# A change to a kernel

A Trainium2 kernel in raw Bass. Each change is traced through the code before it is run; then its result is given, and at the end why.

## The inputs

From the reference program:

~~~python
D_MODEL = 1024
BATCH = 1
SEQ = 256
DEPTH = 2
N_MIXERS = 2
HEAD_DIM = 128
GDN_HEADS = D_MODEL // HEAD_DIM
GDN_CONV = 4
GDN_CHUNK = 64
NSA_Q_HEADS = D_MODEL // HEAD_DIM
NSA_KV_HEADS = NSA_Q_HEADS // 4
CMP_LEN = 32
CMP_STRIDE = 16
SLC_BLOCK = 64
SLC_TOPK = 16
WINDOW = 512
NSA_Q_BLOCK = 64
MEM_TOKENS = 256
MEM_HEADS = 4
NUM_BUCKETS = 32
MAX_DISTANCE = 128
D_FF = ((8 * D_MODEL // 3 + 255) // 256) * 256
FFN_CONV = 3
MEM_WIDTH = MEM_HEADS * HEAD_DIM
MIX_WIDTH = D_MODEL + MEM_WIDTH
GDN_COLS = 4 * GDN_HEADS * HEAD_DIM + 2 * GDN_HEADS
NSA_KV_WIDTH = NSA_KV_HEADS * HEAD_DIM
NSA_COLS = NSA_Q_HEADS * HEAD_DIM + 6 * NSA_KV_WIDTH + 3 * NSA_Q_HEADS
N_GDN = (DEPTH + 1) // 2
N_NSA = DEPTH // 2
EPS = 1e-6
GRID_W = 64
CTX_LEN = 256
HEAD_DIM_2 = 64
ATTN_WIDTH = D_MODEL // 2
N_Q_HEADS = ATTN_WIDTH // HEAD_DIM_2
N_KV_HEADS = 2
Q_GROUP = N_Q_HEADS // N_KV_HEADS
KV_WIDTH = N_KV_HEADS * HEAD_DIM_2
ATTN_SCALE = HEAD_DIM_2 ** -0.5
Q_BLOCK = 128
N_MOD = 9
def setup_inputs(seed=0):
    out = dict(first_inputs(seed))
    for name, value in second_inputs(seed + 1).items():
        if name != "x":
            out[name + "_2"] = value
    return out
def setup_inputs(seed=0):
    import zlib
    import numpy as np
    out = dict(_drawn_inputs(seed))
    spreads = {}
    factors = {'norm_mix_w': 3.047,
     'norm_ffn_w': 2.767,
     'mem_norm_w': 8.0,
     'gdn_norm_w': 4.857,
     'nsa_cmp_pos_k': 8.0,
     'nsa_cmp_pos_v': 10.825,
     'ffn_conv_b': 4.04,
     'ctx_2': 5.216,
     'b_mod_2': 3.765,
     'qk_norm_g_2': 8.0,
     'pool_scale_2': 5.241,
     'v_norm_g_2': 5.536,
     'b_sp_2': 5.444,
     'rel_bias': 2.908}
    for name, (base, spread) in spreads.items():
        noise = np.random.default_rng([zlib.crc32(name.encode()), seed]).standard_normal(out[name].shape)
        drawn = base * np.exp(spread * noise) if base else spread * noise
        out[name] = __import__('jax').numpy.asarray(drawn.astype(out[name].dtype))
    for name, factor in factors.items():
        out[name] = (out[name] * factor).astype(out[name].dtype)
    return out
~~~

## The kernel

This version passes the check below. Parts that the changes do not touch are left out, as marked.

~~~python
import math
from dataclasses import dataclass
import numpy as np
import concourse.bass as bass
from concourse import mybir
F32 = mybir.dt.float32
F32R = mybir.dt.float32r
BF16 = mybir.dt.bfloat16
ALU = mybir.AluOpType
ACT = mybir.ActivationFunctionType
AX_X = mybir.AxisListType.X
P = 128
S = 256
D = 1024
DK = D // P
TT2 = S // P
NH = 8
C = 64
NC4 = S // C
F = 2816
FB = F // P
MEMH = 4
NCMP = (S - 32) // 16 + 1
NMOD = 9 * DK
# ... lines 25 to 33 left out
def columns(parts):
    at, out = 0, {}
# ... lines 36 to 46 left out
CST, NCST = columns([
    ("ident", P), ("ones", P), ("tri", P), ("half", P), ("neg", P), ("before", P), ("flip", P),
    ("levels", 6 * P), ("rope", P), ("cos", S), ("sin", S), ("count", 4 * S),
    ("pick", 31), ("pick_half", 30)])
STREAM = [("mem_kv0", 4), ("gdn_in", 18), ("out0", 6), ("ffn0", 33),
          ("mem_kv1", 4), ("nsa_in", 12), ("cmp_k", 2), ("cmp_v", 2), ("out1", 6), ("ffn1", 33),
          ("ffn2c", 33), ("ffn2", 33), ("in_ac", 2), ("in_a", 6), ("out_a", 4), ("ffn3", 33),
          ("ffn4", 33), ("in_c", 8), ("out_c", 4), ("ffn5", 33)]
NSLOT = sum(n for _, n in STREAM)
# ... lines 56 to 62 stand in the diff
FFN = numbered("ffn0 ffn1 ffn2c ffn2 ffn3 ffn4 ffn5")
CONV = {"ffn0": 0, "ffn1": 1}
COPIED = columns([("mem_kv0", 4), ("gdn_z", 6), ("mem_kv1", 4), ("nsa_in", 12), ("in_ac", 2), ("in_a", 6),
                  ("in_c", 8)])[0]
MIXED = columns([("out0", 6), ("out1", 6), ("out_a", 4), ("out_c", 4)])[0]
TWO = numbered("mem_kv0 mem_kv1 in_ac")
HEADS = columns([("qk", 4), ("o", 2), ("qk2", 2)])[0]
HEAD = numbered("qk o qk2")
UNITS = columns([("gated", 2), ("sparse", 10), ("latent", 4)])[0]
# ... lines 72 to 79 left out
VECTORS = {"ffn0": Vectors(40, 0, "c_ctx", 0), "ffn1": Vectors(40, 0, "c", 40), "ffn2c": Vectors(40, 40, "c", 80),
           "ffn2": Vectors(40, 80, "c", 120), "ffn3": Vectors(24, 120, "c", 160)}
def up_slot(name, j):
    base = SLOTS[name][0]
# ... lines 84 to 86 left out
class Memory:
    def __init__(self, nc, src, y, scratch):
        self.src, self.y, self.scratch = src, y, scratch
# ... lines 90 to 100 left out
        self.PROJ = sbuf("PROJ", [36, S])
        self.MIX = sbuf("MIX", [12, S])
        self.KV = sbuf("KV", [DK, S])
        at_areas = nc.sbuf_base
        self.AR = [sbuf(f"AR{n}", [2048]) for n in range(5)]
        self.STATE = sbuf("STATE", [NH, P])
        self.VNEW = sbuf("VNEW", [NH, P])
# ... lines 108 to 113 left out
        self.RINV = sbuf("RINV", [S])
        self.RINV2 = sbuf("RINV2", [S])
# ... lines 116 to 121 left out
        self.XH = over("XH", [12, S], F32R, at_areas)
        self.XL = over("XL", [12, S], F32R, at_areas + 12 * S * 4)
# ... lines 124 to 128 left out
        self.ACC = nc.alloc_psum_tensor("ACC", [P, 4, 512], F32)
        self.WRK = nc.alloc_psum_tensor("WRK", [P, 4, 512], F32)
        self.ident, self.ones = self.c("ident"), self.c("ones")
        self.H = self.AR[3][:, :].rearrange("p (k t) -> p k t", t=S)
        self.squares = self.AR[4][:, :].rearrange("p (k t) -> p k t", t=S)
        self.HID = self.AR[3][:, 0:4 * S].rearrange("p (j t) -> p j t", t=S)
        self.COND = {"c": self.VNEW[:, :, :].rearrange("p h d -> p (h d)"),
                     "c_ctx": self.STATE[:, :, :].rearrange("p h d -> p (h d)")}
    def v(self, name, k=0, n=None):
        a, b = VEC[name]
        return self.vec[:, a + k:(a + k + n if n else b)]
# ... lines 140 to 147 left out
    def half_gate(self, layer, part, which):
        at = 360 + 8 * (4 if which == "c_ctx" else layer + part)
        return self.tiny[:, at:at + DK]
    def shift(self, layer, part, which):
        at = part * DK if which == "c_ctx" else layer * NMOD + part * DK
        return (self.modc if which == "c_ctx" else self.mods)[:, at:at + DK]
class Signals:
    def __init__(self, nc):
        new = nc.alloc_semaphore
        self.loaded = {name: new("loaded_" + name) for name in (
            "side0", "side1", "side2", "side3", "vec", "first_cst", "x", "cst", "small", "rows", "tab", "onehot", "c", "c_ctx", "ctx",
            "w_sp", "bsp", "table")}
# ... lines 160 to 164 left out
        self.rooted, self.normed = new("inverse_root"), new("block_normed")
        self.xhigh, self.xlow = new("x_high"), new("x_low")
        self.copied = new("slot_copied")
        self.sums, self.added = new("down_sums_ready"), new("sums_added")
        self.mix_high, self.mix_low = new("mix_high"), new("mix_low")
        self.tapped, self.convolved = new("gate_tapped"), new("gate_convolved")
        self.gated, self.valued = new("gate_through_silu"), new("gate_by_value")
# ... lines 172 to 199 left out
        self.cmp_silu, self.cmp_turned, self.cmp_hidden = new("compressed_silu"), new("compressed_turned"), new("compressed_hidden")
        self.cmp, self.cmp_out = new("compressed"), new("compressed_copied")
        self.vt, self.vt_out = new("values_turned"), new("values_turned_copied")
        self.cs, self.cs_diff, self.cs_exp, self.cs_prob = new("cmp_scores"), new("cmp_scores_less_max"), new("cmp_exp"), new("cmp_weights")
# ... lines 204 to 210 stand in the diff
    def __init__(self, sem):
        self.sem, self.n = sem, 0
    def up(self):
        self.n += 1
        return self.sem, 1
    def now(self):
        return self.sem, self.n
def heads(ap, h=NH):
    return ap.rearrange("p (h i) -> p h i", h=h)
# ... lines 220 to 223 left out
def flat(ps, a, b):
    return ps[:, a:b, :].rearrange("p b c -> p (b c)")
def head_cols(a):
    return [slice(a * 1024 + h * P, a * 1024 + (h + 1) * P) for h in range(NH)]
class GatedDelta:
    def __init__(self, m):
        t = m.tiny
        two = lambda at: t[:, at:at + 16].rearrange("p (t h) -> p t h", t=2)
# ... lines 232 to 250 left out
        self.vtok = m.MIX[:, 8:12, :].rearrange("p b t -> p (b t)").rearrange("p (m h d) -> p m h d", m=TT2, h=MEMH)
# ... lines 252 to 290 left out
        self.vtok = m.AR[2][:, 0:1024].rearrange("p (m j d) -> p m j d", m=TT2, j=4)
# ... lines 292 to 314 left out
class Latent:
# ... lines 316 to 327 left out
        self.vtok = m.AR[2][:, 0:512].rearrange("p (k d) -> p k d", k=4)
        self.PTs = m.PROJ[:, 14:30, :].rearrange("p b t -> p (b t)").rearrange("p (h k q) -> p h k q", h=4, k=4)
        self.units = [self.unit(m, g, a) for g in range(2) for a in range(TT2)]
    def unit(self, m, g, a):
        space = m.ACC if a == 0 else m.WRK
        return Unit(space=space, view=space[:, :, :], prob=heads(m.AR[0 if a == 0 else 3][:, :], 4),
                    stats=m.tiny[:, 336 + 8 * a:344 + 8 * a], scale=C ** -0.5, gate=None,
                    turned=self.PTs[:, :, :, a * P:(a + 1) * P], group=g, half=a)
    def part(self, g, h):
        at = ((g * 4 + h) % 2) * C
# ... lines 338 to 345 stand in the diff
    ident, ones = m.ident, m.ones
    def mm(out, lhsT, rhs, start=True, stop=True, **kw):
        return te.matmul(out, lhsT, rhs, start=start, stop=stop, **kw)
# ... lines 349 to 353 left out
    def add_square(norm, k):
        if norm in PAIRED:
# ... lines 356 to 358 left out
        else:
            te.wait_ge(s.squared, 8 * NORM[norm] + k + 1)
        last = mm(m.WRK[:, 3, 0:S], ones, m.squares[:, k, :], k == (norm in PAIRED), k == DK - 1)
        if k == DK - 1:
            last.then_inc(s.summed, 1)
    def sum_of_squares(norm):
        for k in range(DK):
            add_square(norm, k)
    def project(slots, bank_free, parts, beside={}, blocks=lambda u: (0, 1), release=False):
        def tile(u, b, k, start):
            return mm3(m.WRK[:, u % 3, b * S:(b + 1) * S], slots[u], b * DK + k, m.XH[:, k, :], m.XL[:, k, :],
                       start, k == DK - 1, skip_group_check=True)
        def beside_slot(u):
            if u in beside:
                beside[u]()
        together = parts and not release
        if together:
            for u in range(2):
                te.wait_ge(s.split, slots[u] + 1)
            for k in range(DK):
                te.wait_ge(s.xlow, 8 * PARTS[parts] + k + 1)
                for u in range(2):
                    for b in range(2):
                        last = tile(u, b, k, k == 0 and b == 0)
                    if k == DK - 1:
                        last.then_inc(s.used, 1)
            for u in range(2):
                beside_slot(u)
        for u in range(2 if together else 0, len(slots)):
            free = bank_free(u)
            if free:
                te.wait_ge(*free)
            te.wait_ge(s.split, slots[u] + 1)
            for b in blocks(u):
                for k in range(DK):
                    if parts and u == 0 and b == 0:
                        te.wait_ge(s.xlow, 8 * PARTS[parts] + k + 1)
                    last = tile(u, b, k, k == 0)
                    if release and u == len(slots) - 1 and b == 1 and k < DK - 1:
                        last.then_inc(s.x_read, 1)
            last.then_inc(s.used, 1)
            beside_slot(u)
    def copied(name):
        return lambda u: (s.copied, COPIED[name][0] + u - 2) if u >= 3 else None
# ... lines 403 to 406 left out
        for kk in range(2):
# ... lines 408 to 410 left out
    def last_down(n, source, norm):
        for c in range(DK):
            for kk in range(2):
                last = mm3(m.sum_of(c), n, kk * DK + c, *source(kk), False, True, skip_group_check=True)
            if c % 2 and c < DK - 1:
                last.then_inc(s.sums, 1)
            elif c == DK - 1:
                last.then_inc(s.used, 1)
            if norm and c >= 3:
                add_square(norm, c - 3)
# ... lines 421 to 433 stand in the diff
                last_down(n, source, norm)
    def feed_forward(name, parts, after=None, early=None, beside=None, norm=None):
        base = FB * FFN[name]
        def up_tile(j, b, k, start):
            n = up_slot(name, j)
            return mm3(m.WRK[:, j % 4, b * S:(b + 1) * S], n, b * DK + k, m.XH[:, k, :], m.XL[:, k, :],
# ... lines 440 to 450 left out
        def up(j):
            if j >= 4:
                te.wait_ge(s.hid_low, base + j - 3)
            te.wait_ge(s.split, up_slot(name, j) + 1)
            for b in range(2):
                for k in range(DK):
                    last = up_tile(j, b, k, k == 0)
            last.then_inc(s.used, 1)
# ... lines 459 to 482 left out
    def head_norm(name, pieces, half):
        base, n = HEADS[name][0], 4 * pieces
        sums = m.WRK[0:16, 3, 0:S]
# ... lines 486 to 507 left out
    def attend(units, use, scores, values):
        base = UNITS[use][0]
        for n in range(len(units) + 2):
# ... lines 511 to 516 left out
            if 1 <= n <= len(units):
# ... lines 518 to 520 left out
                for h in range(u.count):
                    for kt in range(kts):
                        at = h * kts + kt
# ... lines 524 to 536 left out
    def gated_delta_mixer():
# ... lines 538 to 562 left out
        for a in range(TT2):
            tok = slice(a * P, (a + 1) * P)
# ... lines 565 to 591 left out
        for a in range(TT2):
            tok = slice(a * P, (a + 1) * P)
# ... lines 594 to 609 left out
        for n in range(NC4):
# ... lines 611 to 613 left out
            at = [slice(a * 1024 + h * P + r * C, a * 1024 + h * P + (r + 1) * C) for h in range(NH)]
# ... lines 615 to 646 left out
    def sparse_mixer():
# ... lines 648 to 656 left out
        for n, slots in enumerate((SLOTS["cmp_k"], SLOTS["cmp_v"])):
            te.wait_ge(s.window_low, n + 1)
            for half, slot in enumerate(slots):
                te.wait_ge(s.split, slot + 1)
                high, low = m.parts(slot)
                for l in range(16):
                    at = slice((half * 16 + l) * 30, (half * 16 + l) * 30 + 30)
# ... lines 664 to 725 left out
    def latent_mixer():
        w = Latent(m)
        project(SLOTS["in_ac"], copied("in_ac"), "hc", {0: lambda: sum_of_squares("attn")}, release=True)
        te.wait_ge(s.copied, COPIED["in_ac"][1])
        project(SLOTS["in_a"], copied("in_a"), "attn", blocks=lambda u: (0, 1) if u < 5 else (0,))
        te.wait_ge(s.copied, COPIED["in_a"][1])
# ... lines 732 to 758 left out
        te.wait_ge(s.pooled, 1)
        for g in range(4):
            last = mm(m.WRK[:, 2 + g // 2, (g % 2) * S:(g % 2 + 1) * S], m.s("pool_w")[:, g * P:(g + 1) * P],
                      w.pooled[:, g, :])
# ... lines 763 to 784 stand in the diff
    sum_of_squares("mem0")
    project(SLOTS["mem_kv0"], copied("mem_kv0"), "mem0", {1: lambda: sum_of_squares("mix0")}, release=True)
    te.wait_ge(s.copied, COPIED["mem_kv0"][1])
    gated_delta_mixer()
    te.wait_ge(s.mixed, 1)
    out_projection("out0", "ffn0")
    feed_forward("ffn0", "ffn0", beside="mem1")
    project(SLOTS["mem_kv1"], copied("mem_kv1"), "mem1", {1: lambda: sum_of_squares("mix1")}, release=True)
    te.wait_ge(s.copied, COPIED["mem_kv1"][1])
    sparse_mixer()
    te.wait_ge(s.mem_out, 2)
    out_projection("out1", "ffn1")
    feed_forward("ffn1", "ffn1", beside="ctx")
    feed_forward("ffn2c", "ctx", "ffn1", early="final", beside="x2")
    feed_forward("ffn2", "x2", "ffn2c", beside="hc")
    latent_mixer()
    out_projection("out_a", "ffn3")
# ... lines 802 to 808 stand in the diff
    own = Own(s.scalar)
    halves = [0]
    def copy(out, in_, **kw):
        return ac.activation(out, in_, ACT.Copy, **kw)
    def round_half():
# ... lines 814 to 821 left out
        cols = slice(half * HALF, (half + 1) * HALF)
        copy(m.high[:, n % HIGH, cols], m.raw[:, n % RAW, cols]).then_inc(s.rounded, 1)
    def round_slot():
        round_half()
        round_half()
    def root_table():
        ac.preload_act_table_set("natural_log_exp_and_others")
    def inverse_root(out, sums, scale, done):
        rows = out.shape[0]
        ac.activation(out, sums, ACT.Ln, scale=scale, bias=m.epsc[0:rows, 0:1]).then_inc(*own.up())
        ac.wait_ge(*own.now())
        ac.activation(out, out, ACT.Exp, scale=-0.5).then_inc(done, 1)
    def root_of_sums(norm, dst):
        ac.wait_ge(s.summed, NORM[norm] + 1)
        inverse_root(dst[:, :], m.WRK[:, 3, 0:S], 1.0 / D, s.rooted)
    def squares(source, ready=None):
        for k in range(DK):
            if ready:
                ac.wait_ge(ready[0], ready[1] + k + 1)
            ac.activation(m.squares[:, k, :], source[:, k, :], ACT.Square).then_inc(s.squared, 1)
    def high_part(norm, k, shift=None):
        ac.wait_ge(s.normed, 8 * NORM[norm] + k + 1)
        if shift is None:
            copy(m.XH[:, k, :], m.H[:, k, :]).then_inc(s.xhigh, 1)
        else:
            ac.activation(m.XH[:, k, :], m.H[:, k, :], ACT.Identity, bias=shift[:, k:k + 1]).then_inc(s.xhigh, 1)
    def high_parts(norm, shift=None):
        for k in range(DK):
            high_part(norm, k, shift)
    def rms_norm(norm, source, ready, shift=None):
# ... lines 852 to 854 left out
    def project_two(name, copy_slot, norm, source, ready, shift=None):
        slots = SLOTS[name]
        squares(source, ready)
        for u, n in enumerate(slots):
# ... lines 859 to 866 left out
            copy_slot(u).then_inc(s.copied, 1)
        high_part(norm, DK - 1, shift)
    def copy_slots(slots, copy_slot):
        for u, n in enumerate(slots):
            round_slot()
            ac.wait_ge(s.used, n + 1)
            copy_slot(u).then_inc(s.copied, 1)
    def bank(u):
# ... lines 875 to 885 stand in the diff
        base, conv = FB * FFN[name], CONV.get(name)
        def gate(j):
            return m.WRK[:, j % 4, 0:S]
        def high_part(j):
            if j >= 4:
                ac.wait_ge(s.used, down_slot(name, (j - 4) // 2) + 1)
            ac.wait_ge(s.valued, base + j + 1)
            copy(m.HIDH[:, j % 4, :], m.HID[:, j % 4, :]).then_inc(s.hid_high, 1)
        def silu(j):
            ac.wait_ge(s.convolved, base + j + 1)
            ac.activation(m.HID[:, j % 4, :], m.HID[:, j % 4, :], ACT.Silu).then_inc(s.gated, 1)
        def up(j):
            n = up_slot(name, j)
            if conv is None:
                round_slot()
                ac.wait_ge(s.used, n + 1)
                ac.activation(m.HID[:, j % 4, :], gate(j), ACT.Silu).then_inc(s.gated, 1)
                high_part(j)
                return
            if j:
                silu(j - 1)
            round_slot()
            if j:
                high_part(j - 1)
            ac.wait_ge(s.used, n + 1)
            ac.activation(m.HID[:, j % 4, :], gate(j), ACT.Identity, scale=m.v("ffn_conv", (conv * 3 + 2) * FB + j, 1),
                          bias=m.v("ffn_bias", conv * FB + j, 1)).then_inc(s.tapped, 1)
# ... lines 913 to 942 left out
    def weigh(unit):
        for h in range(unit.count):
            last = ac.activation(unit.prob[:, h, :], unit.view[:, h, :], ACT.Exp, bias=unit.max[:, h:h + 1],
                                 scale=unit.scale, accum_out=unit.total[:, h:h + 1])
        last.then_inc(s.weighted, 1)
    def attend(units, use, values):
        base = UNITS[use][0]
# ... lines 950 to 961 left out
    def gated_delta_mixer():
        g = GatedDelta(m)
        ac.wait_ge(s.loaded["cst"], 16)
        for u, n in enumerate(SLOTS["gdn_in"][:12]):
# ... lines 966 to 970 left out
            for b in range(2):
                last = copy(m.PROJ[:, 2 * u + b + 2, :], bank(u)[:, b, :],
                            scale=m.v("gdn_conv", 3 * 3 * NH + 2 * u + b, 1))
# ... lines 974 to 976 left out
        def z_and_queries(u):
            at = (26 + 2 * u) % 36
            return copy(m.PROJ[:, at:at + 2, :], bank(u))
        slots = SLOTS["gdn_in"][12:]
# ... lines 981 to 991 left out
        ac.activation(g.w1, g.w1, ACT.Exp, scale=-1.0).then_inc(*own.up())
        ac.wait_ge(*own.now())
        ac.activation(g.w1, g.w1, ACT.Ln, bias=m.epsc[:, 1:2])
# ... lines 995 to 1042 left out
    def sparse_mixer():
# ... lines 1044 to 1051 left out
        for n, slots in enumerate((SLOTS["cmp_k"], SLOTS["cmp_v"])):
# ... lines 1053 to 1072 left out
        def values(u):
            if u.group == 4:
                ac.wait_ge(s.valued_out, 4)
                copy(m.MIX[:, 8:12, :], flat(m.ACC, 0, 2).rearrange("p (h q) -> p h q", h=MEMH)).then_inc(s.mem_out, 1)
        attend(w.units, "sparse", values)
    def latent_mixer():
# ... lines 1079 to 1096 left out
        ac.wait_ge(s.copied, COPIED["in_a"][1])
        head_norm("qk2", w.qk, C)
        ac.wait_ge(s.vt, 2)
        copy(m.AR[2][:, 0:512], m.WRK[:, 3, :]).then_inc(s.vt_out, 1)
        def values(u):
            ac.wait_ge(s.valued_out, 5 + u.group)
            copy(m.MIX[:, 2 * u.group:2 * u.group + 2, :], m.WRK[:, 0:2, 0:S]).then_inc(s.latent_out, 1)
# ... lines 1104 to 1119 stand in the diff
    for k in range(DK):
        if k % 2 == 0:
            ac.wait_ge(s.loaded[f"side{k // 2}"], 16)
        ac.activation(m.squares[:, k, :], m.SIDE[:, k, :], ACT.Square).then_inc(s.squared, 1)
    round_slot()
    root_of_sums("mem0", m.RINV)
    high_parts("mem0")
    round_slot()
    ac.wait_ge(s.loaded["x"], 16)
    project_two("mem_kv0", to(m.KV), "mix0", m.X, None)
    gated_delta_mixer()
    ac.wait_ge(s.mixed, 1)
# ... lines 1132 to 1134 left out
    for name in ("c", "c_ctx"):
        ac.wait_ge(s.loaded[name], 16)
        ac.activation(m.COND[name], m.COND[name], ACT.Silu).then_inc(s.cond, 1)
    def side_norm(norm, shift=None):
# ... lines 1139 to 1145 left out
    ac.wait_ge(s.mixed, 2)
    ac.dma_start(m.SIDE[:, :, :], m.src["ctx"]).then_inc(s.loaded["ctx"], 16)
    ac.wait_ge(s.turned_copied, UNITS["sparse"][1])
    ac.dma_start(m.KV[:, 0:4, :], m.src["w_sp"].rearrange("p (k t) -> p k t", t=S)).then_inc(s.loaded["w_sp"], 16)
# ... lines 1150 to 1152 left out
    def context_squares():
        ac.wait_ge(s.loaded["ctx"], 16)
# ... lines 1155 to 1163 left out
    ac.wait_ge(s.mixed, 3)
    ac.wait_ge(s.latent_out, 2)
    out_projection("out_a")
    rms_norm("ffn3", m.X, (s.added, 8 * SUMS["out_a"]), m.shift(0, 6, "c"))
    feed_forward("ffn3")
    rms_norm("ffn4", m.X, (s.added, 8 * SUMS["ffn3"]), m.shift(1, 0, "c"))
# ... lines 1170 to 1177 stand in the diff
def vector_program(nc, m, s):
    ve = nc.vector
    own = Own(s.vector)
    ident = m.ident
# ... lines 1182 to 1189 left out
        last = ve.tensor_tensor(m.low[:, n % RAW, cols], m.raw[:, n % RAW, cols],
                                m.high[:, n % HIGH, cols].bitcast(F32), ALU.subtract)
        if half:
            last.then_inc(s.split, 1)
    def low_slot():
        low_half()
        low_half()
    def pair_sums(norm):
        for k in range(1, DK, 2):
            ve.wait_ge(s.squared, 8 * NORM[norm] + k + 1)
            ve.tensor_tensor(m.squares[:, k, :], m.squares[:, k - 1, :], m.squares[:, k, :], ALU.add
                             ).then_inc(s.paired, 1)
    def low_part(norm, k, shift=None):
        ve.wait_ge(s.xhigh, 8 * PARTS[norm] + k + 1)
        ve.scalar_tensor_tensor(m.XL[:, k, :], m.H[:, k, :], 0.0 if shift is None else shift[:, k:k + 1],
                                m.XH[:, k, :].bitcast(F32), ALU.add, ALU.subtract).then_inc(s.xlow, 1)
    def normed(norm, dst, source, gain, rinv, shift=None, parts=False):
        for k in range(DK):
            ve.scalar_tensor_tensor(dst[:, k, :], source[:, k, :], gain[:, k:k + 1], rinv[:, :], ALU.mult, ALU.mult
                                    ).then_inc(s.normed, 1)
            if parts and k:
                low_part(norm, k - 1, shift)
        if parts:
            low_part(norm, DK - 1, shift)
    def rms_norm(norm, dst, source, gain, shift=None, parts=True):
        if norm not in PAIRED:
            low_slot()
        ve.wait_ge(s.rooted, NORM[norm] + 1)
        normed(norm, dst, source, gain, m.RINV, shift, parts)
    def project_two(name, norm, source, gain, shift=None):
        slots = SLOTS[name]
        pair_sums(norm)
        for u in range(len(slots)):
            low_slot()
            if u == len(slots) // 2 - 1:
                ve.wait_ge(s.rooted, NORM[norm] + 1)
# ... lines 1226 to 1228 left out
    def add_sums(name, dst, gate=None):
        base = 3 * SUMS[name]
        for c in range(DK):
            if c % 2 == 0 and c < DK - 2:
                ve.wait_ge(s.sums, base + c // 2 + 1)
            elif c == DK - 2:
                ve.wait_ge(s.used, SLOTS[name][-1] + 1)
            if gate is None:
                ve.tensor_tensor(dst[:, c, :], m.sum_of(c), dst[:, c, :], ALU.add).then_inc(s.added, 1)
# ... lines 1238 to 1250 stand in the diff
        at = vectors.before + u
        dst = m.modc if vectors.which == "c_ctx" else m.mods
        ve.wait_ge(s.mod_arrived[at % MODS], 16 * (at // MODS + 1))
        ve.scalar_tensor_tensor(m.MRING[:, at % MODS, :], m.MRING[:, at % MODS, :], 1.0, m.COND[vectors.which],
                                ALU.mult, ALU.mult, accum_out=dst[:, vectors.first + u:vectors.first + u + 1]
                                ).then_inc(s.mod_used, 1)
    def feed_forward(name, early=None, after_early=None, beside=None, after_beside=None):
        base, conv, vectors = FB * FFN[name], CONV.get(name), VECTORS.get(name)
        def by_value(j):
            ve.wait_ge(s.gated, base + j + 1)
            out = m.HID[:, j % 4, :]
            ve.tensor_tensor(out, out, m.WRK[:, j % 4, S:2 * S], ALU.mult).then_inc(s.valued, 1)
        def low_hidden(j):
            ve.wait_ge(s.hid_high, base + j + 1)
            ve.tensor_tensor(m.HIDL[:, j % 4, :], m.HID[:, j % 4, :], m.HIDH[:, j % 4, :].bitcast(F32), ALU.subtract
                             ).then_inc(s.hid_low, 1)
        def up(j):
            if conv is None:
                low_slot()
                by_value(j)
                low_hidden(j)
                return
            if j:
                by_value(j - 1)
            low_slot()
            if j:
                low_hidden(j - 1)
            gate, out = m.WRK[:, j % 4, 0:S], m.HID[:, j % 4, :]
            tap = lambda t: m.v("ffn_conv", (conv * 3 + t) * FB + j, 1)
            ve.wait_ge(s.tapped, base + j + 1)
            ve.scalar_tensor_tensor(out[:, 1:S], gate[:, 0:S - 1], tap(1), out[:, 1:S], ALU.mult, ALU.add
                                    ).then_inc(*own.up())
            ve.wait_ge(*own.now())
            ve.scalar_tensor_tensor(out[:, 2:S], gate[:, 0:S - 2], tap(0), out[:, 2:S], ALU.mult, ALU.add
                                    ).then_inc(s.convolved, 1)
# ... lines 1286 to 1307 left out
    def head_norm(name, pieces, half, factors):
        base = HEADS[name][0]
# ... lines 1310 to 1332 left out
    def attend(units, use, values):
        base = UNITS[use][0]
# ... lines 1335 to 1341 left out
    def gated_delta_mixer():
        g = GatedDelta(m)
        ve.wait_ge(s.loaded["cst"], 16)
        for u in range(12):
            low_slot()
            bank = m.WRK[:, u % 3, :].rearrange("p (b t) -> p b t", b=2)
# ... lines 1348 to 1513 left out
    def input_gain(layer, part, which):
        ve.wait_ge(*own.now())
        ve.scalar_tensor_tensor(m.gain[:, :], m.shift(layer, 3 * part + 1, which), 1.0,
                                m.v("norm_g", (layer * 3 + part) * DK, DK), ALU.add, ALU.mult).then_inc(*own.up())
        ve.wait_ge(*own.now())
# ... lines 1519 to 1522 left out
    def add_bias(dst, first, n, made):
        ve.wait_ge(s.mod_used, made)
        ve.tensor_tensor(dst, dst, m.v("b_mod", first, n), ALU.add).then_inc(*own.up())
    def half_gate(layer, part, which):
        gate = m.half_gate(layer, part, which)
        ve.wait_ge(*own.now())
        ve.tensor_scalar(gate, m.shift(layer, 3 * part + 2, which), 0.5, None, ALU.mult).then_inc(*own.up())
        return gate
    def latent_mixer():
# ... lines 1532 to 1536 left out
        ve.wait_ge(s.copied, COPIED["in_a"][1])
        head_norm("qk2", w.qk, True, [m.v("qk_norm", n, 1) for n in range(2)])
        ve.wait_ge(s.roped, 1)
        ve.tensor_tensor(w.turn, w.swapped, over_rows(m.c("sin"), 6), ALU.mult).then_inc(*own.up())
        for dst, part in ((m.PROJ[:, 0:4, :], w.turn[:, 0:4, :]), (w.KK[:, :, S:2 * S], w.turn[:, 4:6, :])):
            ve.tensor_tensor(dst, dst, over_rows(m.c("cos"), dst.shape[1]), ALU.mult).then_inc(*own.up())
            ve.wait_ge(*own.now())
            last = ve.tensor_tensor(dst, dst, part, ALU.add)
        last.then_inc(s.rope_done, 1)
        attend(w.units, "latent", lambda u: None)
        ve.wait_ge(s.pool_out, 1)
        for g in range(4):
            last = ve.tensor_scalar(m.MIX[:, 4 + g, :], m.WRK[:, 2 + g // 2, (g % 2) * S:(g % 2 + 1) * S],
                                    m.v("pool_scale", g, 1), None, ALU.mult)
# ... lines 1551 to 1566 stand in the diff
    ve.memset(m.STATE[:, :, :], 0.0)
    ve.memset(m.tab[BUCKETS:BUCKETS + 1, :], NEG).then_inc(s.made, 1)
    ve.wait_ge(s.made, 1)
    ve.wait_ge(s.loaded["vec"], 16)
    ve.wait_ge(s.loaded["first_cst"], 16)
    low_slot()
    ve.wait_ge(s.rooted, NORM["mem0"] + 1)
    normed("mem0", m.H, m.SIDE, m.v("mem_norm", 0, DK), m.RINV, None, True)
    low_slot()
    ve.wait_ge(s.loaded["x"], 16)
# ... lines 1577 to 1594 left out
    def tokens_norm():
        ve.wait_ge(s.normed, 8 * NORM["final"] + 8)
# ... lines 1597 to 1607 left out
    ve.wait_ge(*own.now())
# ... lines 1609 to 1617 left out
    modulated("ffn3", m.X, 0, 2, "c")
    feed_forward("ffn3")
    add_sums("ffn3", m.X, gate)
    add_bias(m.mods[:, 15 * DK:18 * DK], 15 * DK, 3 * DK, 184)
    gate = half_gate(1, 0, "c")
    modulated("ffn4", m.X, 1, 0, "c")
    feed_forward("ffn4")
# ... lines 1625 to 1631 stand in the diff
    feed_forward("ffn5")
    add_sums("ffn5", m.X, gate)
    assert halves[0] >= 2 * NSLOT
def gpsimd_program(nc, m, s):
    po = nc.gpsimd
    own = Own(s.pool)
    def modulation_loads(vectors):
        for u in range(vectors.n):
            at = vectors.before + u
            if at >= MODS:
                po.wait_ge(s.mod_used, at - MODS + 1)
            layer_block = vectors.first + u
            po.dma_start(m.MRING[:, at % MODS, :], m.src["wmod"][layer_block, :, :]).then_inc(s.mod_arrived[at % MODS], 16)
    def bias_table():
        po.wait_ge(s.bias_copied, 1)
        po.dma_start(m.scratch, m.onehot[0:NH, :]).then_inc(s.bias_stored, 16)
        po.wait_ge(s.bias_stored, 16)
        over = bass.AP(tensor=m.scratch.tensor, offset=0, ap=[[1, P], [512, NH], [1, 384]])
        po.wait_ge(s.mod_used, 40)
        po.dma_start(Sparse(m).table, over).then_inc(s.loaded["table"], 16)
    def pool_windows():
        w = Latent(m)
        wide, pa, pb = w.wide, w.pa, w.pb
        po.wait_ge(s.copied, COPIED["in_a"][1])
        po.memset(pa, 0.0)
        po.memset(pb, 0.0).then_inc(*own.up())
        po.wait_ge(*own.now())
        po.tensor_copy(pa[:, :, 8:8 + S], w.pool).then_inc(*own.up())
        po.wait_ge(*own.now())
        po.tensor_tensor(pb[:, :, 1:wide], pa[:, :, 0:wide - 1], pa[:, :, 1:wide], ALU.add).then_inc(*own.up())
        po.wait_ge(*own.now())
        po.tensor_tensor(pa[:, 1:4, 1:wide - 1], pb[:, 1:4, 0:wide - 2], pb[:, 1:4, 2:wide], ALU.add).then_inc(*own.up())
        po.wait_ge(*own.now())
        po.tensor_tensor(pb[:, 2:4, 2:wide - 2], pa[:, 2:4, 0:wide - 4], pa[:, 2:4, 4:wide], ALU.add).then_inc(*own.up())
        po.wait_ge(*own.now())
        po.tensor_tensor(pa[:, 3:4, 4:wide - 4], pb[:, 3:4, 0:wide - 8], pb[:, 3:4, 8:wide], ALU.add).then_inc(*own.up())
        po.wait_ge(*own.now())
# ... lines 1669 to 1671 left out
        po.wait_ge(*own.now())
        po.tensor_tensor(w.pooled, w.pooled, w.pool, ALU.subtract).then_inc(s.pooled, 1)
    po.wait_ge(s.mixed, 1)
    for name in ("c", "c_ctx"):
        po.dma_start(m.COND[name], m.src[name].partition_broadcast(P)).then_inc(s.loaded[name], 16)
    modulation_loads(VECTORS["ffn0"])
    bias_table()
    po.wait_ge(s.mem_out, 2)
    modulation_loads(VECTORS["ffn1"])
    modulation_loads(VECTORS["ffn2c"])
    modulation_loads(VECTORS["ffn2"])
    pool_windows()
# ... lines 1684 to 1690 stand in the diff
        sy.dma_start(dst, source).then_inc(s.loaded[name], 16)
    def fill(n):
        if n >= RAW:
            sy.wait_ge(s.used, n - RAW + 1)
        sy.dma_start(m.raw[:, n % RAW, :], m.src["weights"][n, :, :]).then_inc(s.arrived[n % RAW], 16)
    src = m.src
# ... lines 1697 to 1711 left out
    for k in range(0, DK, 2):
        sy.wait_ge(s.added, 8 * SUMS["ffn5"] + k + 2)
# ... lines 1714 to 1722 left out
def shape_constants():
# ... lines 1724 to 1748 left out
    axis = np.where(((i % C) // 32 == 0)[:, None], (t // 64)[None, :], (t % 64)[None, :]).astype(np.float32)
# ... lines 1750 to 1772 left out
def in_slots(w):
    n = w.shape[1] // 256
    return w.reshape(DK, P, n, 2, P).transpose(2, 1, 3, 0, 4).reshape(n, P, TILES * P)
def up_slots(w):
    return w.reshape(DK, P, 2, FB, P).transpose(3, 1, 2, 0, 4).reshape(FB, P, TILES * P)
def down_slots(w):
    return w.reshape(-1, 2, P, D).transpose(0, 2, 1, 3).reshape(-1, P, TILES * P)
# ... lines 1780 to 1785 left out
def kernel(**inputs):
# ... lines 1787 to 1796 left out
    parts = {
        "mem_kv0": in_slots(g["mem_w_kv"][0]),
        "gdn_in": in_slots(np.concatenate([gdn[:, :4096], gdn[:, 4112:]], axis=1)),
        "out0": down_slots(g["w_out"][0]),
        "ffn0": ffn_slots(g["ffn_w_up"][0], g["ffn_w_down"][0]),
        "mem_kv1": in_slots(g["mem_w_kv"][1]),
        "nsa_in": in_slots(np.concatenate([nsa[:, :2560], nsa[:, 2584:]], axis=1)),
        "cmp_k": cmp_(g["nsa_cmp_w1_k"]), "cmp_v": cmp_(g["nsa_cmp_w1_v"]),
# ... lines 1805 to 1811 stand in the diff
    weights = np.concatenate([parts[name] for name, _ in STREAM])
    v = {
        "norm_mix": fm(g["norm_mix_w"]), "norm_ffn": fm(g["norm_ffn_w"]), "final_norm": fm(g["final_norm_w"]),
        "mem_norm": fm(g["mem_norm_w"]), "gdn_conv": fm(g["gdn_conv_w"]), "gdn_norm": fm(g["gdn_norm_w"]),
# ... lines 1816 to 1844 left out
~~~

## The check

Each version is built for the chip and then run in the instruction-level simulator with its race detector on. The run must end, and the outputs must be finite and agree with the reference within bounds. A version can fail by a data race, a semaphore race, a deadlock, NaN or inf, wrong values, a read of memory that it has not written, or a refusal by the build. The simulator fills memory that was never written with NaN and refuses most reads of bytes that still belong to an earlier tile.

## Change 1, to the kernel above

~~~diff
--- before.py
+++ after.py
@@ -56,7 +56,7 @@
 SLOTS = {name: list(range(a, b)) for name, (a, b) in columns(STREAM)[0].items()}
 def numbered(names):
     return {name: n for n, name in enumerate(names.split())}
-NORM = numbered("mem0 mix0 ffn0 mem1 mix1 ffn1 ctx final x2 hc attn ffn3 ffn4 gmlp v ffn5")
+NORM = numbered("mem0 mix0 ffn0 mem1 mix1 ffn1 ctx final x2 hc attn ffn3 ffn4 gmlp ffn5")
 PAIRED = numbered("mix0 mem1 mix1 ctx final x2 hc attn")
 PARTS = numbered("mem0 mix0 ffn0 mem1 mix1 ffn1 ctx x2 hc attn ffn3 ffn4 gmlp ffn5")
 SUMS = numbered("out0 ffn0 out1 ffn1 ffn2c ffn2 out_a ffn3 ffn4 out_c ffn5")
@@ -204,7 +204,10 @@
         self.cs_turned, self.cs_out, self.cs_sum = new("cmp_weights_turned"), new("cmp_weights_copied"), new("cmp_values_summed")
         self.roped, self.rope_done, self.pooled = new("rope_turned"), new("rope_done"), new("pooled")
         self.pool_out = new("pool_projected")
-        self.vn_turned, self.vn_out, self.spatial = new("v_turned"), new("v_turned_copied"), new("spatial_mixed")
+        self.v_scaled, self.v_squared, self.v_summed = new("v_scaled"), new("v_squared"), new("v_squares_summed")
+        self.v_rooted = new("v_root_inverse")
+        self.vn_turned, self.vn_out = new("v_turned"), new("v_turned_copied")
+        self.spatial, self.spatial_out, self.gated_out = new("spatial_mixed"), new("spatial_with_bias"), new("mix_gated")
         self.mixed, self.mem_out, self.latent_out = new("mix_ready"), new("memory_sums_copied"), new("latent_sums_copied")
         self.stored = new("out_stored")
 class Own:
@@ -338,8 +341,12 @@
         return slice(at, at + C), (g * 4 + h) // 2
 class Gmlp:
     def __init__(self, m):
-        self.u, self.v = m.PROJ[:, 0:8, :], m.PROJ[:, 8:16, :]
-        self.vtok = m.AR[1][:, :].rearrange("p (a g c) -> p a g c", a=2, g=NH)
+        self.v, self.u = m.PROJ[:, 0:8, :], m.PROJ[:, 8:16, :]
+        self.scaled = m.H
+        self.vtok = m.PROJ[:, 16:24, :].rearrange("p b t -> p (b t)")
+        self.vtok_of = self.vtok.rearrange("p (a g c) -> p a g c", a=2, g=NH)
+        self.o = m.PROJ[:, 24:32, :]
+        self.bias = heads(m.COND["c"])
         self.wsp = m.KV[:, 0:4, :].rearrange("p b t -> p (b t)").rearrange("p (g q) -> p g q", g=NH)
 def tensor_program(nc, m, s):
     te = nc.tensor
@@ -421,13 +428,13 @@
         if norm:
             for k in range(DK - 3, DK):
                 add_square(norm, k)
-    def out_projection(name, norm):
+    def out_projection(name, norm, first=0):
         open_sums()
         slots = SLOTS[name]
         for u, n in enumerate(slots):
             te.wait_ge(s.split, n + 1)
             te.wait_ge(s.mix_low, MIXED[name][0] + u + 1)
-            source = lambda kk: (m.XH[:, 2 * u + kk, :], m.XL[:, 2 * u + kk, :])
+            source = lambda kk: [x[:, (first + 2 * u + kk) % 12, :] for x in (m.XH, m.XL)]
             if u < len(slots) - 1:
                 add_down(n, source)
             else:
@@ -763,22 +770,29 @@
         last.then_inc(s.pool_out, 1)
     def gmlp():
         w = Gmlp(m)
-        project(SLOTS["in_c"], copied("in_c"), "gmlp")
-        sum_of_squares("v")
-        te.wait_ge(s.normed, 8 * NORM["v"] + 8)
-        for a in range(TT2):
-            for g in range(NH):
-                last = te.transpose(m.ACC[:, 2 * a + g // 4, (g % 4) * P:(g % 4 + 1) * P], m.H[:, g, a * P:(a + 1) * P], ident)
-        last.then_inc(s.vn_turned, 1)
-        te.wait_ge(s.vn_out, 1)
-        te.wait_ge(s.loaded["bsp"], 16)
-        te.wait_ge(s.loaded["w_sp"], 16)
-        for a in range(TT2):
-            for g in range(NH):
-                o = m.WRK[:, 2 * a + g // 4, (g % 4) * P:(g % 4 + 1) * P]
-                mm(o, w.vtok[:, a, g, :], w.wsp[:, g, :], True, False)
-                last = mm(o, ones[0:1, :], m.VNEW[0:1, g, :], False, True)
-            last.then_inc(s.spatial, 1)
+        def turn_values():
+            for a in range(TT2):
+                tok = slice(a * P, (a + 1) * P)
+                for k in range(DK):
+                    if a == 0 and k % 2 == 0:
+                        te.wait_ge(s.v_squared, k // 2 + 1)
+                    last = mm(m.WRK[:, 3, a:a + 1], m.squares[:, k, tok], ones[:, 0:1], k == 0, k == DK - 1)
+            last.then_inc(s.v_summed, 1)
+            te.wait_ge(s.v_scaled, 4)
+            for a in range(TT2):
+                for g in range(NH):
+                    last = te.transpose(m.ACC[:, 2 * a + g // 4, (g % 4) * P:(g % 4 + 1) * P],
+                                        w.scaled[:, g, a * P:(a + 1) * P], ident)
+                last.then_inc(s.vn_turned, 1)
+        def mix_tokens():
+            te.wait_ge(s.loaded["w_sp"], 16)
+            for a in range(TT2):
+                te.wait_ge(s.vn_out, a + 1)
+                for g in range(NH):
+                    last = mm(m.ACC[:, 2 * a + g // 4, (g % 4) * P:(g % 4 + 1) * P], w.vtok_of[:, a, g, :], w.wsp[:, g, :])
+                last.then_inc(s.spatial, 1)
+        project(SLOTS["in_c"], copied("in_c"), "gmlp", {4: turn_values, 5: mix_tokens})
+        te.wait_ge(s.spatial_out, TT2)
     te.wait_ge(s.made, 1)
     te.wait_ge(s.loaded["vec"], 16)
     te.wait_ge(s.loaded["first_cst"], 16)
@@ -802,7 +816,7 @@
     feed_forward("ffn3", "ffn3", norm="ffn4")
     feed_forward("ffn4", "ffn4", norm="gmlp")
     gmlp()
-    out_projection("out_c", "ffn5")
+    out_projection("out_c", "ffn5", 8)
     feed_forward("ffn5", "ffn5")
 def scalar_program(nc, m, s):
     ac = nc.scalar
@@ -875,11 +889,13 @@
         return m.WRK[:, u % 3, :].rearrange("p (b t) -> p b t", b=2)
     def to(dst):
         return lambda u: copy(dst[:, 2 * u:2 * u + 2, :], bank(u))
+    def mix_high(k, first=0):
+        at = (first + 2 * k) % 12
+        copy(m.XH[:, at:at + 2, :], m.MIX[:, 2 * k:2 * k + 2, :]).then_inc(s.mix_high, 1)
     def out_projection(name):
         slots = SLOTS[name]
         for k in range(len(slots)):
-            two = slice(2 * k, 2 * k + 2)
-            copy(m.XH[:, two, :], m.MIX[:, two, :]).then_inc(s.mix_high, 1)
+            mix_high(k)
         for n in slots:
             round_slot()
     def feed_forward(name, early=None, after_early=None, beside_squares=None, beside=None):
@@ -1104,16 +1120,34 @@
         attend(w.units, "latent", values)
     def gmlp():
         w = Gmlp(m)
+        rinv = m.RINV2[:, 0:TT2]
         for u, n in enumerate(SLOTS["in_c"]):
             round_slot()
             ac.wait_ge(s.used, n + 1)
-            ac.activation(m.PROJ[:, 2 * u:2 * u + 2, :], bank(u), ACT.Gelu_apprx_tanh).then_inc(s.copied, 1)
+            two = m.PROJ[:, 2 * u:2 * u + 2, :]
+            ac.activation(two, bank(u), ACT.Gelu_apprx_tanh).then_inc(s.copied, 1)
+            if u < 4:
+                ac.wait_ge(s.copied, COPIED["in_c"][0] + u + 1)
+                ac.activation(m.squares[:, 2 * u:2 * u + 2, :], two, ACT.Square).then_inc(s.v_squared, 1)
+            if u == 4:
+                root_table()
+                ac.wait_ge(s.v_summed, 1)
+                inverse_root(rinv, m.WRK[:, 3, 0:TT2], 1.0 / D, s.v_rooted)
+                ac.wait_ge(s.v_rooted, 1)
+                for a in range(TT2):
+                    ac.wait_ge(s.vn_turned, a + 1)
+                    copy(w.vtok[:, a * 1024:(a + 1) * 1024], flat(m.ACC, 2 * a, 2 * a + 2), scale=rinv[:, a:a + 1]
+                         ).then_inc(s.vn_out, 1)
+            if u == 6:
+                for k in range(2):
+                    ac.wait_ge(s.gated_out, k + 1)
+                    mix_high(k, 8)
         root_table()
-        ac.wait_ge(s.copied, COPIED["in_c"][1])
-        squares(w.v)
-        root_of_sums("v", m.RINV)
-        ac.wait_ge(s.vn_turned, 1)
-        copy(m.AR[1][:, :], flat(m.ACC, 0, 4)).then_inc(s.vn_out, 1)
+        for k in range(2, 4):
+            ac.wait_ge(s.gated_out, k + 1)
+            mix_high(k, 8)
+        for n in SLOTS["out_c"]:
+            round_slot()
     ac.wait_ge(s.made, 1)
     ac.wait_ge(s.loaded["vec"], 16)
     root_table()
@@ -1170,8 +1204,6 @@
     feed_forward("ffn4")
     rms_norm("gmlp", m.X, (s.added, 8 * SUMS["ffn4"]), m.shift(1, 3, "c"))
     gmlp()
-    ac.wait_ge(s.mixed, 4)
-    out_projection("out_c")
     rms_norm("ffn5", m.X, (s.added, 8 * SUMS["out_c"]), m.shift(1, 6, "c"))
     feed_forward("ffn5")
     assert halves[0] >= 2 * NSLOT
@@ -1238,13 +1270,15 @@
             else:
                 ve.scalar_tensor_tensor(dst[:, c, :], m.sum_of(c), gate[:, c:c + 1], dst[:, c, :], ALU.mult, ALU.add
                                         ).then_inc(s.added, 1)
+    def mix_low(name, k, first=0):
+        at = (first + 2 * k) % 12
+        ve.wait_ge(s.mix_high, MIXED[name][0] + k + 1)
+        ve.tensor_tensor(m.XL[:, at:at + 2, :], m.MIX[:, 2 * k:2 * k + 2, :], m.XH[:, at:at + 2, :].bitcast(F32),
+                         ALU.subtract).then_inc(s.mix_low, 1)
     def out_projection(name):
-        slots, base = SLOTS[name], MIXED[name][0]
+        slots = SLOTS[name]
         for k in range(len(slots)):
-            two = slice(2 * k, 2 * k + 2)
-            ve.wait_ge(s.mix_high, base + k + 1)
-            ve.tensor_tensor(m.XL[:, two, :], m.MIX[:, two, :], m.XH[:, two, :].bitcast(F32), ALU.subtract
-                             ).then_inc(s.mix_low, 1)
+            mix_low(name, k)
         for n in slots[:-1]:
             low_slot()
     def modulation(vectors, u):
@@ -1551,16 +1585,35 @@
         last.then_inc(s.mixed, 1)
     def gmlp():
         w = Gmlp(m)
-        for n in SLOTS["in_c"]:
+        def gated(k):
+            ve.wait_ge(s.copied, COPIED["in_c"][0] + 5 + k)
+            two = slice(2 * k, 2 * k + 2)
+            ve.tensor_tensor(m.MIX[:, two, :], w.o[:, two, :], w.u[:, two, :], ALU.mult).then_inc(s.gated_out, 1)
+        for u in range(8):
             low_slot()
-        ve.wait_ge(s.rooted, NORM["v"] + 1)
-        normed("v", m.H, w.v, m.v("v_norm"), m.RINV)
-        for a in range(TT2):
-            ve.wait_ge(s.spatial, a + 1)
-            last = ve.tensor_tensor(m.MIX[:, 0:8, a * P:(a + 1) * P],
-                                    flat(m.WRK, 2 * a, 2 * a + 2).rearrange("p (g t) -> p g t", g=NH),
-                                    w.u[:, :, a * P:(a + 1) * P], ALU.mult)
-        last.then_inc(s.mixed, 1)
+            if u < 4:
+                ve.wait_ge(s.copied, COPIED["in_c"][0] + u + 1)
+                for k in (2 * u, 2 * u + 1):
+                    last = ve.tensor_scalar(w.scaled[:, k, :], w.v[:, k, :], m.v("v_norm", k, 1), None, ALU.mult)
+                last.then_inc(s.v_scaled, 1)
+            if u == 5:
+                ve.wait_ge(s.loaded["bsp"], 16)
+                for a in range(TT2):
+                    ve.wait_ge(s.spatial, a + 1)
+                    ve.tensor_tensor(w.o[:, :, a * P:(a + 1) * P], heads(flat(m.ACC, 2 * a, 2 * a + 2)), w.bias, ALU.add
+                                     ).then_inc(s.spatial_out, 1)
+                ve.wait_ge(s.spatial_out, TT2)
+                gated(0)
+                gated(1)
+            if u == 6:
+                gated(2)
+                mix_low("out_c", 0, 8)
+                mix_low("out_c", 1, 8)
+        gated(3)
+        mix_low("out_c", 2, 8)
+        mix_low("out_c", 3, 8)
+        for n in SLOTS["out_c"][:-1]:
+            low_slot()
     ve.memset(m.zeros[:, :], 0.0)
     ve.memset(m.epsc[:, 0:1], EPS)
     ve.memset(m.epsc[:, 1:4], 1.0)
@@ -1625,7 +1678,6 @@
     add_sums("ffn4", m.X, gate)
     modulated("gmlp", m.X, 1, 1, "c")
     gmlp()
-    out_projection("out_c")
     add_sums("out_c", m.X, m.shift(1, 5, "c"))
     gate = half_gate(1, 2, "c")
     modulated("ffn5", m.X, 1, 2, "c")
@@ -1684,7 +1736,7 @@
     po.wait_ge(s.mixed, 3)
     modulation_loads(VECTORS["ffn3"])
     po.wait_ge(s.mod_used, 184)
-    po.dma_start(m.VNEW[0:1, :, :].rearrange("p h d -> p (h d)"), m.src["bsp"].unsqueeze(0)).then_inc(s.loaded["bsp"], 16)
+    po.dma_start(m.COND["c"], m.src["bsp"].partition_broadcast(P)).then_inc(s.loaded["bsp"], 16)
 def sync_program(nc, m, s):
     sy = nc.sync
     def load(name, dst, source):
@@ -1805,7 +1857,7 @@
         "out1": down_slots(g["w_out"][1]),
         "ffn1": ffn_slots(g["ffn_w_up"][1], g["ffn_w_down"][1]),
         "in_ac": in_slots(in_a[:, 0:512]), "in_a": in_slots(in_a), "out_a": down_slots(g["w_out_a_2"][0]),
-        "in_c": in_slots(g["w_in_c_2"][0]), "out_c": down_slots(g["w_out_c_2"][0]),
+        "in_c": in_slots(np.roll(g["w_in_c_2"][0], D, axis=1)), "out_c": down_slots(g["w_out_c_2"][0]),
     }
     ff = {(i, j): ffn_slots(g["ffn_w13_2"][i, j], g["ffn_w2_2"][i, j]) for i in range(2) for j in range(2)}
     parts.update(ffn2c=ff[0, 0], ffn2=ff[0, 0], ffn3=ff[0, 1], ffn4=ff[1, 0], ffn5=ff[1, 1])
~~~

### Trace

1. Hunks in order.
   - NORM loses "v", so "ffn5" moves from 15 to 14.
   - Signals gains `v_scaled`, `v_squared`, `v_summed`, `v_rooted`, `spatial_out` and `gated_out`.
   - Gmlp: v is PROJ 0:8, u is 8:16, `vtok` is 16:24, `o` is 24:32, `scaled` is `m.H`, `bias` is `COND["c"]`.
   - PE: `out_projection` takes `first`; `gmlp` hangs `turn_values` on slot 4 and `mix_tokens` on slot 5, in WRK bank 3 and ACC.
   - ACT: `mix_high(k, first)` and an interleaved `gmlp`; the wait on `s.mixed` 4 and `out_projection("out_c")` go.
   - DVE: `mix_low`, an interleaved `gmlp`; its `out_projection("out_c")` goes.
   - Pool: bsp is broadcast to 128 partitions of `COND["c"]`.
   - Host: `in_c` columns rolled by D.

2. NORM counts. Do all increments of "v" go with the name? Old "v" made 8 `squared` (`squares(w.v)`), 1 `summed`, 1 `rooted` and 8 `normed`. All four sources are deleted. "ffn5" thus waits `squared` and `normed` from 8*14 and `summed` from 14+1, matching. "v" was never in PARTS or PAIRED.

3. Columns. The width is 2048, so a roll by 1024 swaps the halves. Slots 0..3 now yield v in PROJ 0:8 and slots 4..7 yield u in PROJ 8:16. `np.roll(..., axis=1)` agrees with the class.

4. Memory map. Each AR is 8192 bytes. XH spans 0..12288 and XL spans 12288..24576 from `at_areas`; H is AR3 at 24576 and squares is AR4 at 32768. Could writing `scaled` or squares damage the projection operands in flight? Neither region touches XH or XL. H was last read by ACT's `high_part` and DVE's `low_part`; each `low_part` waits `xhigh`, and the first `scaled` write follows `copied` of slot 0, which PE made only after all `xlow`. Squares were read by PE for the "gmlp" sum; ACT's root waited `summed`. Old `vtok` in AR1 did overlap XH 8..11 and XL 0..3; the new one in PROJ does not.

5. Early mix rows. `(8 + 2k) % 12` gives 8, 10, 0, 2. Rows 8..11 of XH and XL are not read by `project`, which reads k 0..7. Are rows 0..3 written while slot 7 still reads them? k=2 and 3 come after ACT's loop, whose trip u=7 waits `s.used` for slot 7. DVE's `mix_low` for k=2 waits `mix_high`, so XL 0..3 is behind the same matmuls. PE reads `(first + 2*u + kk) % 12`: 8,9,10,11,0,1,2,3. Consistent.

6. Sums of squares. ACT at u=0..3 waits its own `copied` before Square and increments `v_squared` once per slot. PE needs 1, 2, 3, 4 at k = 0, 2, 4, 6. Each output is [128,1]: squares[:,k,tok] stationary against a ones column gives per-token sums on partitions. Does the second group's start spoil column 0? It clears bits across the bank, but, as the Trainium skill's PSUM page says, not data, and column 0 has already finished its group. Bank 3's previous reader, the Ln for "gmlp", precedes `rooted`, `normed` and `xlow`, all awaited by PE.

7. Root and scale. `inverse_root` writes RINV2[:,0:2] from 1/D sums plus eps; ACT waits `v_rooted` 1 before using it as scale. After the transpose partitions are tokens, so a [P,1] scale is the right axis. The gain was applied per channel beforehand in `scaled`. The product equals the old normalized value. The scale pointer form already appears in the printed convolution copy.

8. ACC traffic. PE transposes wait `v_scaled` 4, issued by DVE after `add_sums("ffn4")`, so ACC's previous readers are finished. a=0 fills banks 0,1 and a=1 fills 2,3. ACT reads 0,1 after `vn_turned` 1. `mix_tokens` rewrites 0,1 only after `vn_out` 1, and 2,3 only after `vn_out` 2. DVE reads 0,1 after `spatial` 1 while PE is in 2,3. `te.wait_ge(s.spatial_out, TT2)` closes ACC before `open_sums`. That helper's body is left out.

9. Values. out[c,q] = sum_t vtok[t,c]·wsp[t,q]; the old rank-one bias added bsp[g,q] to every partition. The broadcast row viewed by `heads` as [128,8,128] adds the same. DVE has one PSUM input and one SBUF input, both starting at partition 0, which is legal. For bsp's buffer: modulation reads COND["c"] until `mod_used` 184 = 40·4+24, and Pool waits exactly 184; DVE waits `loaded["bsp"]`.

10. Cycle hunt. The start of the vector program splits two slots, so trip u splits slot u+2. PE slot 4 needs DVE u=2, and `turn_values` needs ACT u=3 and DVE u=3, neither of which needs slot 5. ACT u=4 waits `v_summed`, then `vn_turned`; it has already rounded slot 6. PE slot 5 was split at DVE u=3 and needs `copied` +3. `mix_tokens` needs ACT u=4 only. ACT u=5 rounds slot 7, and DVE u=5 splits it before waiting on `spatial`. PE slot 6 was split at DVE u=4 and needs `copied` +4. ACT u=6 waits `gated_out` 2; gated(0) and gated(1) need `copied` +5 and +6, done by ACT u=5. gated(2) needs +7, incremented before that wait. The ring waits in lines 814 to 821 are left out, but the order of roundings is unchanged.

11. End of the loop on slots. gated(3) needs `copied` +8, from ACT u=7; ACT then takes `gated_out` 3 and 4. `mix_low` 3 and 4 follow. ACT rounds four more slots and DVE splits three, with a fourth in the ffn5 norm's `low_slot`: the deleted `out_projection` had the same counts. If rounding a later slot needs out_c[0] used, PE already has `mix_low` 1 from DVE u=6.

12. DVE dependencies on itself. `o` is written and then read by gated behind `wait_ge(s.spatial_out, TT2)`. MIX is read in `mix_low` behind `mix_high`, which ACT raises after `gated_out`. `v_scaled` hangs on the second of two in-order instructions. PROJ 24:32 last served latent work (24:30) or an earlier mixer (30:32), many semaphores earlier.

13. Removed `mixed`: the fourth increment and ACT's wait on 4 both go; the only later printed use is Pool's wait on 3. ACT and PE no longer await a whole mix, but `gated_out` covers each pair.

14. Tables: `root_table()` at u=4 is followed by Gelu at u=5. A back-end pass normally loads the set before each activation that needs it, by the Trainium skill's activation page, so this should only cost time.

15. Weighing. No fault has emerged. The riskiest new access is `mix_high`/`mix_low` into XH and XL 0..3 while the projection ends; `ac.wait_ge(s.used, n + 1)` at u=7 closes it. Residual doubt lies in unseen ring waits and `open_sums`. The forecast is that the check should be met.

Verdict before the run: it passes the check (chance of passing: 88 in 100).

### Result

The version passed the check. It also gave the right result on a Trainium2 chip.

## Why change 1 passed

A near version deadlocked:

~~~text
DeadlockException: Deadlock detected!
simulate(): machine quiescent with 42 timeline(s) still parked — deadlock:
  core 0 I-15603: parked on SemWait { wait: SyncWait { sync_type: semaphore, id: 233, ant_name: Some("v_turned_copied"), wait_mode: sem_ge_imm, wait_value: Some(1), wait_reg: None }, receive_overhead_ns: 29 }
  core 0 I-20299: parked on SemWait { wait: SyncWait { sync_type: semaphore, id: 126, ant_name: Some("scalar_own"), wait_mode: sem_ge_imm, wait_value: Some(21), wait_reg: None }, receive_overhead_ns: 8 }
[cut]
~~~

From that version to this one:

~~~diff
--- before.py
+++ after.py
@@ -206,4 +206,5 @@
         self.pool_out = new("pool_projected")
         self.v_scaled, self.v_squared, self.v_summed = new("v_scaled"), new("v_squared"), new("v_squares_summed")
+        self.v_rooted = new("v_root_inverse")
         self.vn_turned, self.vn_out = new("v_turned"), new("v_turned_copied")
         self.spatial, self.spatial_out, self.gated_out = new("spatial_mixed"), new("spatial_with_bias"), new("mix_gated")
@@ -840,9 +841,9 @@
     def root_table():
         ac.preload_act_table_set("natural_log_exp_and_others")
-    def inverse_root(out, sums, scale, done, by=1):
+    def inverse_root(out, sums, scale, done):
         rows = out.shape[0]
         ac.activation(out, sums, ACT.Ln, scale=scale, bias=m.epsc[0:rows, 0:1]).then_inc(*own.up())
         ac.wait_ge(*own.now())
-        ac.activation(out, out, ACT.Exp, scale=-0.5).then_inc(done, by)
+        ac.activation(out, out, ACT.Exp, scale=-0.5).then_inc(done, 1)
     def root_of_sums(norm, dst):
         ac.wait_ge(s.summed, NORM[norm] + 1)
@@ -1132,6 +1133,6 @@
                 root_table()
                 ac.wait_ge(s.v_summed, 1)
-                inverse_root(rinv, m.WRK[:, 3, 0:TT2], 1.0 / D, *own.up())
-                ac.wait_ge(*own.now())
+                inverse_root(rinv, m.WRK[:, 3, 0:TT2], 1.0 / D, s.v_rooted)
+                ac.wait_ge(s.v_rooted, 1)
                 for a in range(TT2):
                     ac.wait_ge(s.vn_turned, a + 1)
~~~

The most breakable place is the inverse root inside `gmlp`. `inverse_root` raises the scalar engine's own counter with its Ln, waits for it with `ac.wait_ge(*own.now())`, and only then issues the Exp that carries `done`.

The passing version hands it `s.v_rooted`, so the Ln alone carries the latest count of `own`, and the outer wait is `ac.wait_ge(s.v_rooted, 1)`.

The near version passed `*own.up()` as the argument. Python evaluates it before the call, so `n` has already risen once for the Exp; the Ln's `own.up()` raises it again. The inner wait then asks for a value that needs the Exp's increment as well, yet the Exp stands behind that wait on the same engine.

The message fits: one timeline is parked on `scalar_own` at 21, so on this reading the Ln brings it to 20 (likely). Another is parked on `v_turned_copied` at 1: likely TensorE, since `vn_out` is raised only after the root.

The deciding rule comes from the code: a count must not be reserved for an instruction issued after a wait on that count or a higher one. The message confirms the wait that stuck.

The trace in hindsight. The forecast was right. Step 10 carried most of the deadlock question; its slot counts recount correctly (trip u splits u+2; `copied` +2, +3, +4 for slots 4, 5, 6). Step 7 read `v_rooted` 1 rightly, but never traced the Ln's inner `own` wait, where the near version broke.

Step 13 is false in "the only later printed use is Pool's wait on 3": `ac.wait_ge(s.mixed, 3)` is printed too, and no printed wait follows the removed fourth increment. Its conclusion stands. Step 6 says too much in "all awaited by PE": of the three, `project` waits on `xlow` alone, and `rooted` and `normed` come before it through the other engines. Its conclusion stands too.

Steps 8 and 10 rested on left-out lines (`open_sums`, the ring waits); the previous use of RINV2 was not examined in step 7. The pass settles these for the simulator, and the chip run gave the right result.

To carry over. When a helper takes a completion signal and also counts and waits on the engine's own semaphore, check that its caller does not pass that same counter: trace when each `own.up()` is evaluated against the instruction that carries it.
